# A change to a kernel

A Trainium2 kernel in raw Bass. Each change is traced through the code before it is run; then its result is given, and at the end why.

## The inputs

From the reference program:

~~~python
D_MODEL = 1024
BATCH = 1
SEQ = 512
DEPTH = 2
GDN_HEADS = 8
GDN_HEAD_DIM = 128
GDN_WIDTH = GDN_HEADS * GDN_HEAD_DIM
CONV_K = 4
GDN_CHUNK = 64
DSA_HEADS = 8
DSA_HEAD_DIM = 128
DSA_WIDTH = DSA_HEADS * DSA_HEAD_DIM
IDX_HEADS = 8
IDX_HEAD_DIM = 64
TOPK_MAX = 256
DSA_QBLK = 64
ROPE_THETA = 10000.0
FF_DIM = -(-8 * D_MODEL // (3 * 256)) * 256
NORM_EPS = 1e-6
IN_SIZES = (
    3 * GDN_WIDTH,
    GDN_WIDTH,
    GDN_HEADS,
    GDN_HEADS,
    3 * DSA_WIDTH,
    IDX_HEADS * IDX_HEAD_DIM,
    IDX_HEAD_DIM,
    IDX_HEADS,
    D_MODEL,
    D_MODEL,
)
IN_COLS = 3 * GDN_WIDTH + GDN_WIDTH + 2 * GDN_HEADS + 3 * DSA_WIDTH + IDX_HEADS * IDX_HEAD_DIM + IDX_HEAD_DIM + IDX_HEADS + 2 * D_MODEL
kernel_name = "hybrid_gdn_dsa_gated_block"
_drawn_inputs = setup_inputs
def setup_inputs(seed: int = 0) -> dict:
    key = jax.random.key(seed)
    ks = jax.random.split(key, 15)
    f32 = jnp.float32
    def normal(k, shape, scale):
        return jax.random.normal(k, shape, f32) * scale
    def gain(k, shape):
        return 1.0 + 0.02 * jax.random.normal(k, shape, f32)
    x = normal(ks[0], (BATCH, SEQ, D_MODEL), 1.0)
    norm_mix = gain(ks[1], (DEPTH, D_MODEL))
    w_in = normal(ks[2], (DEPTH, D_MODEL, IN_COLS), D_MODEL ** -0.5)
    conv_w = normal(ks[3], (DEPTH, CONV_K, 3 * GDN_WIDTH), CONV_K ** -0.5)
    a_log = jnp.log(jax.random.uniform(ks[4], (DEPTH, GDN_HEADS), f32, minval=1.0, maxval=16.0))
    dt = jnp.exp(jax.random.uniform(ks[5], (DEPTH, GDN_HEADS), f32, minval=math.log(1e-3), maxval=math.log(1e-1)))
    dt_bias = dt + jnp.log(-jnp.expm1(-dt))
    gdn_norm = gain(ks[6], (DEPTH, GDN_HEAD_DIM))
    w_out_gdn = normal(ks[7], (DEPTH, GDN_WIDTH, D_MODEL), GDN_WIDTH ** -0.5)
    w_out_dsa = normal(ks[8], (DEPTH, DSA_WIDTH, D_MODEL), DSA_WIDTH ** -0.5)
    w_o = normal(ks[9], (DEPTH, D_MODEL, D_MODEL), D_MODEL ** -0.5)
    norm_ffn = gain(ks[10], (DEPTH, D_MODEL))
    w_gate_up = normal(ks[11], (DEPTH, D_MODEL, 2 * FF_DIM), D_MODEL ** -0.5)
    w_down = normal(ks[12], (DEPTH, FF_DIM, D_MODEL), FF_DIM ** -0.5)
    norm_final = gain(ks[13], (D_MODEL,))
    return {"x": x, "norm_mix": norm_mix, "w_in": w_in, "conv_w": conv_w, "a_log": a_log,
            "dt_bias": dt_bias, "gdn_norm": gdn_norm, "w_out_gdn": w_out_gdn, "w_out_dsa": w_out_dsa,
            "w_o": w_o, "norm_ffn": norm_ffn, "w_gate_up": w_gate_up, "w_down": w_down,
            "norm_final": norm_final}
def setup_inputs(seed=0):
    import zlib
    import numpy as np
    out = dict(_drawn_inputs(seed))
    spreads = {}
    factors = {'gdn_norm': 4.998, 'norm_final': 7.504, 'norm_ffn': 3.983}
    for name, (base, spread) in spreads.items():
        noise = np.random.default_rng([zlib.crc32(name.encode()), seed]).standard_normal(out[name].shape)
        drawn = base * np.exp(spread * noise) if base else spread * noise
        out[name] = __import__('jax').numpy.asarray(drawn.astype(out[name].dtype))
    for name, factor in factors.items():
        out[name] = (out[name] * factor).astype(out[name].dtype)
    return out
~~~

## The kernel

This version passes the check below. Parts that the changes do not touch are left out, as marked.

~~~python
from contextlib import ExitStack
import numpy as np
import concourse.bass as bass
from concourse import mybir
P = 128
F32 = mybir.dt.float32
F32R = mybir.dt.float32r
ALU = mybir.AluOpType
ACT = mybir.ActivationFunctionType
DEPTH, SEQ, D = 2, 512, 1024
KD = D // P
NH, HD = 8, 128
NC = SEQ // P
# ... lines 14 to 30 left out
T_DOWN = KF
# ... lines 32 to 47 left out
V_DT = V_ALOG + NH
VECS = V_DT + NH
LEVELS = [1, 2, 4, 8, 16, 32, 64]
TOP = LEVELS[-1]
# ... lines 52 to 54 left out
M_ID, M_ONE, M_INCL, M_ABOVE, M_CNEG, M_BLOCK, M_ROW, M_LEVEL = 0, 1, 2, 3, 4, 5, 6, 7
# ... lines 56 to 59 left out
class Steps:
    def __init__(self, sem, names):
        self.sem, self.names = sem, names
        self.start = len(names) + 1
        self.at = {n: self.start + i + 1 for i, n in enumerate(names)}
        assert len(self.at) == len(names)
        self.cursor = 0
    def after(self, turn, name):
        return turn * len(self.names) + self.at[name]
    def done(self, turns):
        return turns * len(self.names) + self.start
    def step(self, name):
        assert self.names[self.cursor % len(self.names)] == name, (name, self.names[self.cursor % len(self.names)])
        self.cursor += 1
        return self.sem
def hybrid_trunk(nc, x_t, w_tiles, vecs_in, mats_in, rope_in, out_t):
    with ExitStack() as ctx:
        sem_of = lambda name: ctx.enter_context(nc.semaphore(name))
        base = 16512
        place = [base]
        def sb(name, shape, dt=F32, at=None):
            size = int(np.prod(shape)) * 4
            if at is None:
                at = place[0]
                place[0] += -(-size // 32) * 32
            return nc.alloc_sbuf_tensor_at(name, [P, *shape], dt, offset=at)
# ... lines 86 to 88 left out
        squares = sb("squares", [KD, SEQ], at=place[0])
# ... lines 90 to 96 left out
        vecs_all = sb("vecs_all", [DEPTH * VECS + KD])
        vec = sb("vec", [VECS])
# ... lines 99 to 111 left out
        rms_col = sb("rms_col", [3, NC])
# ... lines 113 to 116 left out
        X = -(-place[0] // 128) * 128
        def slot(k):
            return X + k * ROW
        squares_ffn = sb("squares_ffn", [KD, SEQ], at=slot(24))
        ident, ones = mats[:, M_ID, :], mats[:, M_ONE, :]
# ... lines 122 to 127 stand in the diff
        ixs = [sb(f"ixs_{j}", [SEQ], at=slot(43 + j)) for j in range(2)]
        irl = [sb(f"irl_{j}", [SEQ], at=slot(45 + j)) for j in range(2)]
        w_col = sb("w_col", [NC, IH], at=slot(47))
        ab_col = sb("ab_col", [NC, 16], at=slot(47) + 512)
        nxt = slot(10)
# ... lines 133 to 154 left out
        t_m_both = sb("t_m_both", [2 * NC, P], at=slot(50))
        tt_both = sb("tt_both", [2 * NC, P], at=nxt + 28 * ROW)
        t_m, tt = ([x[:, s * NC:(s + 1) * NC, :] for s in range(2)] for x in (t_m_both, tt_both))
        packed_rows = sb("packed_rows", [2 * NC, SB, SB], at=slot(50))
# ... lines 159 to 161 left out
        front0 = slot(8)
        dx0, dxs, dx1, dxt, rq, rk = (sb(n, [SEQ], at=front0 + j * ROW)
                                      for j, n in enumerate(("dx0", "dxs", "dx1", "dxt", "rq", "rk")))
        dv = sb("dv", [SEQ], at=slot(52))
        d_tanh = sb("d_tanh", [SEQ], at=slot(53))
        sg0 = slot(14)
# ... lines 168 to 174 left out
        oa_lo = sb("oa_lo", [NH, SEQ], F32R, at=slot(0))
# ... lines 176 to 184 left out
        mid_lo = sb("mid_lo", [KF, SEQ], F32R, at=slot(KF))
        f_tanh = [sb(f"f_tanh{j}", [SEQ], at=slot(2 * KF + j)) for j in range(2)]
        f_gate = [sb(f"f_gate{j}", [SEQ], at=slot(2 * KF + 2 + j)) for j in range(2)]
        f_mid = [sb(f"f_mid{j}", [SEQ], at=slot(2 * KF + 4 + j)) for j in range(2)]
        scale_ffn = sb("scale_ffn", [SEQ], at=slot(2 * KF + 6))
        bank = [ctx.enter_context(nc.psum_tensor(f"bank{b}", [P, SEQ], F32)) for b in range(8)]
# ... lines 191 to 224 left out
        def steps(name, names):
            made = Steps(sem_of(name), names)
            every_step[name.rsplit("_", 1)[1]].append(made)
            return made
        ks = range(KD)
# ... lines 230 to 232 left out
        FR = [(0, "z"), (0, "k"), (0, "q"), (1, "k"), (1, "q"), (0, "v"), (1, "v"), (1, "z")]
        MADE = {x: m for m, x in enumerate(FR)}
        CV = [m for m, (s, n) in enumerate(FR) if n != "z"]
        def two(*names):
            return [f"{n}{s}" for n in names for s in range(2)]
# ... lines 238 to 244 stand in the diff
        rms_p = steps("rms_pe", ["ss", "bc"])
        nrm_a = steps("ffnnorm_act", [n for m in ks for n in (f"hi{m}", f"sq{m}")] + ["sqrt"])
        nrm_v = steps("ffnnorm_dve", ["lo0", "lo1"] + [n for m in range(2, KD) for n in (f"sum{m - 1}", f"lo{m}")] + ["var", "rstd", "scale"])
        nrm_p = steps("ffnnorm_pe", ["ss", "bc"])
        IR = [(t, i) for t in TOPK_TILES for i in range(IH)]
# ... lines 250 to 271 left out
        gdn_v = steps("gdn_dve", two("at") + ["red0", "red1", "row", "zact0"] + [m for j in range(SB - 1) for m in (f"col{j}", f"inv{j + 1}")] + ["whole"]
# ... lines 273 to 284 left out
        split_a = steps("split_act", [f"{w}{k}" for w in "ab" for k in ks])
        split_v = steps("split_dve", [f"{w}{k}" for w in "ab" for k in ks])
        mrg_a = steps("merge_act", [m for j in range(2) for m in (f"g{j}", f"hi{j}")])
        mrg_v = steps("merge_dve", [m for j in range(2) for m in (f"g{j}", f"a{j}", f"b{j}", f"m{j}", f"lo{j}")])
        wo_v = steps("wo_dve", [f"h{m}" for m in ks])
        ffn_a = steps("ffn_act", two_of("tanh", "hi"))
# ... lines 291 to 297 stand in the diff
        def fill(early, levels, last, chunks_, tail):
            weight = dict(zip(STAGES[:STAGES.index("sub") + 1], early))
            weight["T0_"] = levels[0]
            for L in LOW:
                weight.update({f"P{L}_": levels[1], f"Y{L}_": 0, f"U{L}_": levels[2]})
            weight.update(zip((f"P{LV[-1]}_", "vt", f"U{LV[-1]}_"), last))
# ... lines 304 to 307 left out
        FILL_WEIGHT = {"mid": fill((12, 5, 4, 3, 3, 1, 19), (8, 9, 3), (4, 2, 6), (6, 6, 5, 4), (6, 4, 5, 11)),
                       "last": fill((8, 3, 2, 2, 1, 0, 13), (5, 5, 1), (2, 1, 3), (3, 3, 2, 1), (3, 8, 0, 0))}
# ... lines 310 to 312 left out
        def kind_of(i):
            return "last" if i == PAIRS - 1 else "mid"
        class Plan:
            def __init__(self, kind):
                tiles = 4 if kind == "last" else len(FR)
                weight = FILL_WEIGHT[kind]
                total = sum(weight[n] for n in SPOTS)
                upto = [round(tiles * 3 * KD * sum(weight[n] for n in SPOTS[:i + 1]) / total) for i in range(len(SPOTS))]
# ... lines 321 to 331 left out
        def _(sp):
            for k in range(0, KD, 2):
                sp.dma_start(h[:, k:k + 2, :], x_t[:, k:k + 2, :]).then_inc(s_x[k // 2], 16)
            sp.dma_start(mats[:, :2, :], mats_in[:, :2, :]).then_inc(s_first, 16)
            sp.dma_start(vecs_all[:], vecs_in).then_inc(s_first, 16)
            for u in range(HALVES):
                if u == RING:
                    sp.dma_start(mats[:, 2:, :], mats_in[:, 2:, :]).then_inc(s_in, 16)
                if u == 4:
                    sp.dma_start(rope[:], rope_in).then_inc(s_rope, 16)
                if u >= RING:
# ... lines 343 to 349 stand in the diff
        def _(pool):
            start_counts(pool, "pool")
            made = [0]
            def w_lo_through(u):
                while made[0] <= min(u, HALVES - 1):
                    j = made[0] % RING
                    pool.wait_ge(s_hi, made[0] + 1)
                    nc.gpsimd.tensor_tensor(w_lo[j][:], w_raw[j][:], w_hi[j][:].bitcast(F32), ALU.subtract).then_inc(s_lo, 1)
                    made[0] += 1
# ... lines 359 to 414 left out
            def xn_lo_of(turn):
                for k in POOL_LO:
                    pool.wait_ge(rms_a.sem, rms_a.after(turn, f"hi{k}"))
                    nc.gpsimd.tensor_tensor(xn_lo[:, k, :], sq[:, k, :], xn_hi[:, k, :].bitcast(F32), ALU.subtract).then_inc(rms_g.step(f"lo{k}"), 1)
            w_lo_through(3)
            for l in range(DEPTH):
                xn_lo_of(l)
                w_lo_after(l, T0_GDN + 8 - 1)
                for i in range(PAIRS - 1):
# ... lines 424 to 429 stand in the diff
            made = [0]
            def w_hi_through(u):
                while made[0] <= min(u, HALVES - 1):
                    j = made[0] % RING
                    act.wait_ge(landed[j], 16 * (made[0] // RING + 1))
                    nc.scalar.activation(w_hi[j][:], w_raw[j][:], ACT.Copy).then_inc(s_hi, 1)
                    made[0] += 1
# ... lines 437 to 440 left out
            def copy(dst, src, scale=1.0):
                return nc.scalar.activation(dst, src, ACT.Copy, scale=scale)
            def square(k):
                nc.scalar.activation(squares[:, k, :], h[:, k, :], ACT.Square).then_inc(rms_a.step(f"sq{k}"), 1)
            def rms_root(turn):
                act.wait_ge(rms_v.sem, rms_v.after(turn, "var"))
                nc.scalar.activation(rms_col[:, 1, :], rms_col[:, 0, :], ACT.Sqrt).then_inc(rms_a.step("sqrt"), 1)
            def rms_hi(turn):
                for k in ks:
                    act.wait_ge(rms_v.sem, rms_v.after(turn, f"y{k}"))
                    copy(xn_hi[:, k, :], sq[:, k, :]).then_inc(rms_a.step(f"hi{k}"), 1)
                    if turn and k == 2:
                        w_hi_after(turn - 1, TILES - 1)
            def swap(dst, src, block, rows):
                for b in range(0, rows, 2 * block):
                    nc.scalar.activation(dst[b:b + block, :], src[b + block:b + 2 * block, :], ACT.Copy)
                    last = nc.scalar.activation(dst[b + block:b + 2 * block, :], src[b:b + block, :], ACT.Copy)
                return last
            def index(l):
                for j in range(5):
# ... lines 461 to 464 left out
                    copy(ix0[j % 2][:], dense[j % 2][:]).then_inc(idx_a.step(f"x{j}"), 1)
                    swap(ixs[j % 2], dense[j % 2], IHD // 2, P if j < 4 else IHD).then_inc(idx_a.step(f"xs{j}"), 1)
                act.wait_ge(idx_v.sem, idx_v.after(l, "r4"))
                copy(ik[IHD:, :], ik[:IHD, :]).then_inc(idx_a.step("k2"), 1)
                act.wait_ge(idx_v.sem, idx_v.after(l, "abs"))
                nc.scalar.activation(small[:, 3, :], small[:, 2, :], ACT.Exp, scale=-1.0).then_inc(idx_a.step("exp_x"), 1)
                nc.scalar.activation(small[:, 9, 0:NH], vec[:, V_ALOG:V_ALOG + NH], ACT.Exp).then_inc(idx_a.step("exp_alog"), 1)
                nc.scalar.activation(small[:, 8, :].rearrange("p (c h) -> p c h", c=NC), ab_col[:, :, NH:], ACT.Exp, scale=-1.0).then_inc(idx_a.step("exp_b"), 1)
# ... lines 473 to 494 left out
            def front(l, i, m, during, split_next=True):
# ... lines 496 to 501 left out
                if n == "z":
# ... lines 503 to 506 left out
                    copy(z_raw[s][:], chunks(dense[j])).then_inc(front_a.step(f"raw{m}"), 1)
                else:
# ... lines 509 to 514 left out
                    copy(conv_acc[b][:], dense[j][:], scale=tap).then_inc(front_a.step(f"tap{m}"), 1)
            def front_tanh(l, i, m):
# ... lines 517 to 519 left out
                nc.scalar.activation(conv_tanh[b][:], conv_acc[b][:], ACT.Tanh, scale=0.5).then_inc(front_a.step(f"tanh{m}"), 1)
            def head_squares(l, i):
                t = l * PAIRS + i
                for s in range(2):
                    act.wait_ge(head_p.sem, head_p.after(t, f"kt{s}"))
                    for c in range(NC):
                        last = nc.scalar.activation(k_sq[s][:, c, :], chunks(bx[s])[:, c, :], ACT.Square, accum_out=rinv[:, s, 1, c:c + 1])
                    last.then_inc(head_a.step(f"sqk{s}"), 1)
            def head_gate(l, i, s):
                t = l * PAIRS + i
                act.wait_ge(head_p.sem, head_p.after(t, f"gb{s}"))
                for c in range(NC):
                    last = nc.scalar.activation(decay[s][:, c, :], chunks(by[s])[:, c, :], ACT.Relu, bias=hcol[:, s, 3, c:c + 1], scale=-1.0)
# ... lines 533 to 541 left out
            def gdn(l, i, tile_of):
# ... lines 543 to 568 left out
                for s in range(2):
                    act.wait_ge(gdn_p.sem, gdn_p.after(t, f"qt{s}"))
                    for c in range(NC):
                        last = nc.scalar.activation(k_b[s][:, c, :], chunks(by[s])[:, c, :], ACT.Square, accum_out=rinv[:, s, 0, c:c + 1])
# ... lines 573 to 588 left out
                for s in range(2):
                    act.wait_ge(gdn_p.sem, gdn_p.after(t, f"vt{s}"))
                    for c in range(NC):
                        last = copy(v_b[s][:, c, :], chunks(bx[s])[:, c, :], scale=hcol[:, s, 0, c:c + 1])
# ... lines 593 to 635 left out
            def dsa(l, hd, ahead):
# ... lines 637 to 639 left out
                def exps(q):
                    n = (q + 1) * P
                    act.wait_ge(dsa_v.sem, dsa_v.after(t, f"n{q}"))
                    nc.scalar.activation(s_m[q][:, :n], s_m[q][:, :n], ACT.Exp, bias=soft[:, 1, q:q + 1],
                                                   scale=HD ** -0.5, accum_out=soft[:, 2, q:q + 1]).then_inc(dsa_a.step(f"e{q}"), 1)
# ... lines 645 to 656 left out
                copy(o_b[:, hd, :], bank[7][:]).then_inc(dsa_a.step("o"), 1)
                if ahead:
                    dsa_front(l, hd + 1, 3)
            def merge_gate(l, i, jm):
# ... lines 661 to 665 left out
                nc.scalar.activation(m_g[jm][:], bank[3 * jm][:], ACT.Tanh, scale=0.5).then_inc(mrg_a.step(f"g{jm}"), 1)
            def merge(l, i):
                t = l * (KD // 2) + i
                for jm in range(2):
# ... lines 670 to 678 left out
                    copy(mg_hi[:, 2 * i + jm, :], m_m[jm][:]).then_inc(mrg_a.step(f"hi{jm}"), 1)
# ... lines 680 to 691 left out
            for l in range(DEPTH):
# ... lines 693 to 712 left out
                for w, src, dst in (("a", o_a, oa_hi), ("b", o_b, ob_hi)):
                    for k in ks:
# ... lines 715 to 720 left out
                        copy(dst[:, k, :], src[:, k, :]).then_inc(split_a.step(f"{w}{k}"), 1)
# ... lines 722 to 726 left out
                for m in ks:
# ... lines 728 to 731 left out
                    copy(xn_hi[:, m, :], h[:, m, :], scale=vec[:, V_FFN + m:V_FFN + m + 1]).then_inc(nrm_a.step(f"hi{m}"), 1)
                    nc.scalar.activation(squares_ffn[:, m, :], h[:, m, :], ACT.Square).then_inc(nrm_a.step(f"sq{m}"), 1)
                w_hi_after(l, T0_UP)
                act.wait_ge(nrm_v.sem, nrm_v.after(l, "var"))
                nc.scalar.activation(rms_col[:, 1, :], rms_col[:, 0, :], ACT.Sqrt).then_inc(nrm_a.step("sqrt"), 1)
                for i in range(KF // 2):
                    t = l * (KF // 2) + i
                    for j in range(2):
# ... lines 740 to 743 left out
                        nc.scalar.activation(f_tanh[j][:], f_gate[j][:], ACT.Tanh, scale=0.5).then_inc(ffn_a.step(f"tanh{j}"), 1)
                        tile_done(l, n + 1)
                        w_hi_after(l, n + 1)
                        act.wait_ge(ffn_v.sem, ffn_v.after(t, f"mid{j}"))
                        copy(mid_hi[:, 2 * i + j, :], f_mid[j][:]).then_inc(ffn_a.step(f"hi{j}"), 1)
                only_hi(l, T0_DOWN, T_DOWN - 2)
                last = T0_DOWN + T_DOWN - 1
# ... lines 751 to 759 stand in the diff
            V = nc.vector
            def tile_done(l, n):
                dve.wait_ge(s_tile, 2 * (l * TILES + n + 1))
            def tt_(out, a, b, op):
                return V.tensor_tensor(out, a, b, op)
            def stt(out, a, scalar, b, op0, op1):
# ... lines 766 to 775 stand in the diff
                dve.wait_ge(rms_a.sem, rms_a.after(turn, "sqrt"))
                V.reciprocal(rms_col[:, 2, :], rms_col[:, 1, :]).then_inc(rms_v.step("rstd"), 1)
                dve.wait_ge(rms_p.sem, rms_p.after(turn, "bc"))
            def rms(turn, gain0):
                stats(turn)
                for k in ks:
                    stt(sq[:, k, :], h[:, k, :], vec[:, gain0 + k:gain0 + k + 1], bank[3][:], ALU.mult, ALU.mult).then_inc(rms_v.step(f"y{k}"), 1)
                    if k in (1, 3, 5, 7):
                        mine = k if k == KD - 1 else k - 1
                        dve.wait_ge(rms_a.sem, rms_a.after(turn, f"hi{mine}"))
                        tt_(xn_lo[:, mine, :], sq[:, mine, :], xn_hi[:, mine, :].bitcast(F32), ALU.subtract).then_inc(rms_v.step(f"lo{mine}"), 1)
            def rotary(steps_, turn, out, x0, xs, cos, sin, names, rows=P):
                tt_(out, x0[:rows, :], cos[:rows], ALU.mult).then_inc(steps_.step(names[0]), 1)
                dve.wait_ge(steps_.sem, steps_.after(turn, names[0]))
                tt_(xs[:rows, :], xs[:rows, :], sin[:rows], ALU.mult).then_inc(steps_.step(names[1]), 1)
                dve.wait_ge(steps_.sem, steps_.after(turn, names[1]))
                tt_(out, out, xs[:rows, :], ALU.add).then_inc(steps_.step(names[2]), 1)
            def index(l):
# ... lines 794 to 806 left out
                tt_(ch(0), ab_col[:, :, :NH], dt, ALU.add).then_inc(idx_v.step("xa"), 1)
# ... lines 808 to 810 left out
                tt_(sm(2), sm(0), sm(1), ALU.max).then_inc(idx_v.step("abs"), 1)
                dve.wait_ge(idx_v.sem, idx_v.after(l, "abs"))
                dve.wait_ge(idx_a.sem, idx_a.after(l, "exp_x"))
                V.tensor_scalar(sm(4), sm(3), 1.0, None, ALU.add).then_inc(idx_v.step("u"), 1)
# ... lines 815 to 819 left out
                tt_(sm(12), sm(5), sm(6), ALU.add).then_inc(idx_v.step("den"), 1)
# ... lines 821 to 824 left out
                tt_(sm(7), sm(7), sm(6), ALU.add).then_inc(idx_v.step("lnm"), 1)
                dve.wait_ge(idx_v.sem, idx_v.after(l, "lnm"))
                tt_(sm(7), sm(7), sm(3), ALU.mult).then_inc(idx_v.step("lny"), 1)
                dve.wait_ge(idx_v.sem, idx_v.after(l, "lny"))
                tt_(sm(7), sm(7), sm(13), ALU.mult).then_inc(idx_v.step("log1p"), 1)
# ... lines 830 to 832 left out
                tt_(sm(7), sm(7), sm(1), ALU.add).then_inc(idx_v.step("soft"), 1)
                dve.wait_ge(idx_v.sem, idx_v.after(l, "soft"))
                ea = small[:, 9, :NH].unsqueeze(1).to_broadcast([P, NC, NH])
                stt(ch(14), ch(7), -1.0, ea, ALU.mult, ALU.mult).then_inc(idx_v.step("g"), 1)
                dve.wait_ge(idx_v.sem, idx_v.after(l, "g"))
                V.tensor_scalar(sm(8), sm(8), 1.0, None, ALU.add).then_inc(idx_v.step("b1"), 1)
# ... lines 839 to 846 left out
                tt_(sm(11), sm(10), bank[4][:, :32], ALU.subtract).then_inc(idx_v.step("togo"), 1)
# ... lines 848 to 860 left out
                for t in TOPK_TILES:
                    stt(left[t][:, t * P:], mats[:, M_CNEG, :], FILL / NEG, left[t][:, t * P:], ALU.mult, ALU.add).then_inc(idx_v.step(f"mask{t}"), 1)
# ... lines 863 to 933 left out
            def gdn(l, i, tile_of):
# ... lines 935 to 1005 left out
                for s in range(2):
                    dve.wait_ge(gdn_p.sem, gdn_p.after(t, f"U{L}_{s}"))
                    old = tt[s][:TOP, :, TOP:]
                    tt_(old, old, chunks(bz[s])[:TOP, :, TOP:], ALU.subtract).then_inc(gdn_v.step(f"U{L}_{s}"), 1)
                stages(f"U{L}_")
                for c in range(NC):
                    if c:
                        for s in range(2):
                            dve.wait_ge(gdn_p.sem, gdn_p.after(t, f"R{c}_{s}"))
                            tt_(v_b[s][:, c, :], v_b[s][:, c, :], chunks(by[s])[:, c, :], ALU.subtract).then_inc(gdn_v.step(f"R{c}_{s}"), 1)
# ... lines 1016 to 1032 left out
                stt(ocol[:], ocol[:], 4.0 / HD, rinv[:, :, 0, :], ALU.mult, ALU.add).then_inc(gdn_v.step("ovar"), 1)
# ... lines 1034 to 1041 left out
                for s in range(2):
                    tt_(o_s[s][:], chunks(bz[s]), over_free(ocol[:, s, :]), ALU.mult).then_inc(gdn_v.step(f"osc{s}"), 1)
# ... lines 1044 to 1048 left out
            def dsa_front(l, hd, m):
# ... lines 1050 to 1057 left out
                elif m == 3:
                    dve.wait_ge(dsa_fa.sem, dsa_fa.after(t, "ga"))
                    V.tensor_scalar(sg_a[:, hd, :], d_tanh[:], 0.5, 0.5, ALU.mult, ALU.add).then_inc(dsa_fv.step("ga"), 1)
            def dsa(l, hd, ahead):
                t = l * NH + hd
                dve.wait_ge(bias_v.sem, bias_v.done(l + 1))
                def row_max(q):
# ... lines 1065 to 1067 left out
                    V.tensor_copy(held[:, 1 + q:2 + q], ones[:, 0:1]).then_inc(dsa_v.step(f"go{q}"), 1)
                    V.tensor_tensor_reduce(
                        out=s_m[q][:, :n], in0=bank[3 + q][:, :n], in1=bias, scale=1.0, scalar=-3.0e38,
                        op0=ALU.add, op1=ALU.max, accum_out=soft[:, 0, q:q + 1]).then_inc(dsa_v.step(f"m{q}"), 1)
# ... lines 1072 to 1089 left out
            def merge(l, i):
                t = l * (KD // 2) + i
                for jm in range(2):
                    m, n = 2 * i + jm, T0_MERGE + 6 * i + 3 * jm
                    dve.wait_ge(mrg_a.sem, mrg_a.after(t, f"g{jm}"))
                    V.tensor_scalar(m_g[jm][:], m_g[jm][:], 0.5, 0.5, ALU.mult, ALU.add).then_inc(mrg_v.step(f"g{jm}"), 1)
                    tile_done(l, n + 1)
                    tt_(m_a[jm][:], bank[3 * jm + 1][:], sg_a[:, m, :], ALU.mult).then_inc(mrg_v.step(f"a{jm}"), 1)
                    dve.wait_ge(mrg_v.sem, mrg_v.after(t, f"a{jm}"))
                    tile_done(l, n + 2)
                    tt_(m_g[jm][:], bank[3 * jm + 2][:], m_g[jm][:], ALU.mult).then_inc(mrg_v.step(f"b{jm}"), 1)
                    dve.wait_ge(mrg_v.sem, mrg_v.after(t, f"b{jm}"))
                    dve.wait_ge(mrg_a.sem, mrg_a.after(t - 1, f"hi{jm}"))
                    tt_(m_m[jm][:], m_a[jm][:], m_g[jm][:], ALU.add).then_inc(mrg_v.step(f"m{jm}"), 1)
                    dve.wait_ge(mrg_v.sem, mrg_v.after(t, f"m{jm}"))
                    dve.wait_ge(mrg_a.sem, mrg_a.after(t, f"hi{jm}"))
# ... lines 1106 to 1112 stand in the diff
                dve.wait_ge(dn_v.sem, dn_v.done(l))
                V.tensor_copy(vec[:], vecs_all[:, VECS * l:VECS * (l + 1)]).then_inc(s_vec, 1)
                dve.wait_ge(s_vec, l + 1)
                rms(l, V_MIX)
                front_start(l, 0)
# ... lines 1118 to 1138 left out
                for w, hi, src, dst in (("a", oa_hi, o_a, oa_lo), ("b", ob_hi, o_b, ob_lo)):
                    for k in ks:
                        dve.wait_ge(split_a.sem, split_a.after(l, f"{w}{k}"))
                        tt_(dst[:, k, :], src[:, k, :], hi[:, k, :].bitcast(F32), ALU.subtract).then_inc(split_v.step(f"{w}{k}"), 1)
                for i in range(KD // 2):
                    merge(l, i)
                for m in ks:
                    tile_done(l, T0_WO + m)
                    tt_(h[:, m, :], h[:, m, :], bank[m % 4][:], ALU.add).then_inc(wo_v.step(f"h{m}"), 1)
                    if m >= 2:
                        dve.wait_ge(nrm_a.sem, nrm_a.after(l, f"sq{m - 1}"))
                        if m > 2:
                            dve.wait_ge(nrm_v.sem, nrm_v.after(l, f"sum{m - 2}"))
                        tt_(squares_ffn[:, 0, :], squares_ffn[:, 0, :], squares_ffn[:, m - 1, :], ALU.add).then_inc(nrm_v.step(f"sum{m - 1}"), 1)
                    dve.wait_ge(nrm_a.sem, nrm_a.after(l, f"hi{m}"))
                    dve.wait_ge(wo_v.sem, wo_v.after(l, f"h{m}"))
                    stt(xn_lo[:, m, :], h[:, m, :], vec[:, V_FFN + m:V_FFN + m + 1], xn_hi[:, m, :].bitcast(F32),
                        ALU.mult, ALU.subtract).then_inc(nrm_v.step(f"lo{m}"), 1)
                dve.wait_ge(nrm_p.sem, nrm_p.after(l, "ss"))
                V.tensor_scalar(rms_col[:, 0, :], bank[4][:, :NC], 1.0 / D, EPS, ALU.mult, ALU.add).then_inc(nrm_v.step("var"), 1)
                dve.wait_ge(nrm_a.sem, nrm_a.after(l, "sqrt"))
                V.reciprocal(rms_col[:, 2, :], rms_col[:, 1, :]).then_inc(nrm_v.step("rstd"), 1)
                dve.wait_ge(nrm_p.sem, nrm_p.after(l, "bc"))
                V.tensor_copy(scale_ffn[:], bank[5][:]).then_inc(nrm_v.step("scale"), 1)
                dve.wait_ge(nrm_v.sem, nrm_v.after(l, "scale"))
                for i in range(KF // 2):
                    t = l * (KF // 2) + i
                    for j in range(2):
                        one = 2 * i + j
                        tile_done(l, T0_UP + 4 * i + 2 * j)
                        tt_(f_gate[j][:], bank[2 * j][:], scale_ffn[:], ALU.mult).then_inc(ffn_v.step(f"g{j}"), 1)
                        dve.wait_ge(ffn_a.sem, ffn_a.after(t, f"tanh{j}"))
                        stt(f_gate[j][:], f_tanh[j][:], 1.0, f_gate[j][:], ALU.add, ALU.mult).then_inc(ffn_v.step(f"gate{j}"), 1)
                        tile_done(l, T0_UP + 4 * i + 2 * j + 1)
                        dve.wait_ge(ffn_a.sem, ffn_a.after(t - 1, f"hi{j}"))
                        tt_(f_mid[j][:], bank[2 * j + 1][:], scale_ffn[:], ALU.mult).then_inc(ffn_v.step(f"u{j}"), 1)
                        dve.wait_ge(ffn_v.sem, ffn_v.after(t, f"u{j}"))
                        stt(f_mid[j][:], f_gate[j][:], 0.5, f_mid[j][:], ALU.mult, ALU.mult).then_inc(ffn_v.step(f"mid{j}"), 1)
                        dve.wait_ge(ffn_v.sem, ffn_v.after(t, f"mid{j}"))
                        dve.wait_ge(ffn_a.sem, ffn_a.after(t, f"hi{j}"))
                        tt_(mid_lo[:, one, :], f_mid[j][:], mid_hi[:, one, :].bitcast(F32), ALU.subtract).then_inc(ffn_v.step(f"lo{j}"), 1)
                for m in ks:
                    if m < KD - 1:
                        dve.wait_ge(dn_p.sem, dn_p.after(l, f"m{m}"))
                    else:
                        dve.wait_ge(s_tile, 2 * (l + 1) * TILES)
# ... lines 1185 to 1195 stand in the diff
            def mm(out, lhsT, rhs, start=True, stop=True):
                return nc.tensor.matmul(out, lhsT, rhs, start=start, stop=stop)
            class Dense:
                def __init__(self, l, first, tiles, bank_free, x=None, x_ready=None, banks=dense):
                    self.banks = banks
# ... lines 1201 to 1205 left out
                def issue(self, count):
                    for n in range(self.n, min(self.n + count, self.products)):
# ... lines 1208 to 1217 left out
                        ins = mm(self.banks[m % len(self.banks)][:], w[u % RING][:, k % HALF, :], (lo if p == 2 else hi)[:, k, :],
                                 start=(k == 0 and p == 0), stop=(k == KD - 1 and p == 2))
                        if k % HALF == HALF - 1 and p == 2:
                            ins.then_inc(s_tile, 1)
                    self.n += count
                def finish(self):
                    self.issue(self.products - self.n)
            def stats(turn):
# ... lines 1226 to 1234 stand in the diff
            def xn_ready(turn, k, low):
                if not low:
                    pe.wait_ge(rms_a.sem, rms_a.after(turn, f"hi{k}"))
                elif k in POOL_LO:
                    pe.wait_ge(rms_g.sem, rms_g.after(turn, f"lo{k}"))
                else:
                    pe.wait_ge(rms_v.sem, rms_v.after(turn, f"lo{k}"))
            def spread(dst, col):
                for c in range(NC):
                    last = nc.tensor.transpose(chunks(dst)[:, c, :], col[:, c:c + 1].to_broadcast([P, P]), ident)
                return last
            def columns(dst, src):
                for c in range(NC):
                    last = nc.tensor.transpose(chunks(dst)[:, c, :], src[:, c, :], ident)
                return last
            def per_chunk(dst, lhsT, rhs):
                for c in range(NC):
                    last = mm(chunks(dst)[:, c, :], lhsT[:, c, :], rhs[:, c, :])
                return last
            def index(l, d):
# ... lines 1255 to 1266 left out
                mm(bank[4][:, 0:32], mats[:, M_INCL, :], small[:, 14, :])
                mm(bank[4][:, 32:64], ones, small[:, 14, :]).then_inc(idx_p.step("cum"), 1)
                pe.wait_ge(idx_a.sem, idx_a.after(l, "k2"))
                pe.wait_ge(idx_v.sem, idx_v.after(l, "togo"))
                for u, (t, i) in enumerate(IR):
# ... lines 1272 to 1278 left out
                    mm(bank[2 + u % 4][:, :n], iq[r:r + IHD, i // 2, t * P:(t + 1) * P], ik[r:r + IHD, :n]).then_inc(idx_p.step(f"lg{t}_{i}"), 1)
# ... lines 1280 to 1316 left out
            def head_gates(l, i):
                t = l * PAIRS + i
                pe.wait_ge(head_v.sem, head_v.after(t, "hcol"))
                for s in range(2):
                    spread(by[s], hcol[:, s, 3, :]).then_inc(head_p.step(f"gb{s}"), 1)
# ... lines 1322 to 1328 left out
            def gdn(l, i, d):
# ... lines 1330 to 1356 left out
                pe.wait_ge(gdn_v.sem, gdn_v.after(t, "row"))
# ... lines 1358 to 1395 left out
                for s in range(2):
# ... lines 1397 to 1399 left out
                    for c in range(NC):
                        last = mm(chunks(by[s])[:TOP, c, :TOP], mt[L % 2][s][:TOP, c, TOP:], t_m[s][:TOP, c, :TOP])
# ... lines 1402 to 1408 left out
                for s in range(2):
# ... lines 1410 to 1412 left out
                    for c in range(NC):
                        last = mm(chunks(bz[s])[:TOP, c, TOP:], p1[s][TOP:, c, :TOP], tt[s][TOP:, c, TOP:])
# ... lines 1415 to 1451 left out
            def dsa(l, hd, d, last_head=False):
# ... lines 1453 to 1464 left out
                for q in qt4:
                    pe.wait_ge(dsa_v.sem, dsa_v.after(t, f"p{q}"))
                    for b in range(q + 1):
                        last = nc.tensor.transpose(chunks(bank[3 + q])[:, b, :], s_m[q][:, b * P:(b + 1) * P], ident)
# ... lines 1469 to 1471 left out
                    for b in range(q + 1):
                        last = mm(chunks(bank[7])[:, q, :], v_tok[:, b, :], p_t[q][:, b, :], b == 0, b == q)
# ... lines 1474 to 1479 left out
            for l in range(DEPTH):
# ... lines 1481 to 1492 left out
                def merge(i):
# ... lines 1494 to 1505 left out
                    def x_ready(m, k, low):
                        if i == 0 and m in (1, 2):
                            made = split_v if low else split_a
                            pe.wait_ge(made.sem, made.after(l, f"{' ab'[m]}{k}"))
# ... lines 1510 to 1524 left out
                def merged_ready(m, k, low):
                    if m == 0:
                        made = mrg_v if low else mrg_a
                        pe.wait_ge(made.sem, made.after(l * (KD // 2) + k // 2, f"{'lo' if low else 'hi'}{k % 2}"))
                Dense(l, T0_WO, KD, wo_bank_free, lambda m: (mg_hi, mg_lo), merged_ready, bank[:4]).finish()
                def up(i):
# ... lines 1531 to 1535 left out
                    def x_ready(m, k, low):
                        if i == 0 and m == 0:
                            made = nrm_v if low else nrm_a
                            pe.wait_ge(made.sem, made.after(l, f"{'lo' if low else 'hi'}{k}"))
# ... lines 1540 to 1542 left out
                for tk in range(NC):
                    tokens = slice(tk * P, (tk + 1) * P)
                    if tk == 0:
                        pe.wait_ge(nrm_v.sem, nrm_v.after(l, f"sum{KD - 2}"))
                        pe.wait_ge(nrm_a.sem, nrm_a.after(l, f"sq{KD - 1}"))
                    mm(bank[4][:, tk:tk + 1], squares_ffn[:, 0, tokens], ones[:, 0:1], True, False)
                    last = mm(bank[4][:, tk:tk + 1], squares_ffn[:, KD - 1, tokens], ones[:, 0:1], False, True)
                last.then_inc(nrm_p.step("ss"), 1)
                first_up.issue(2 * KD)
                pe.wait_ge(nrm_v.sem, nrm_v.after(l, "rstd"))
                spread(bank[5], rms_col[:, 2, :]).then_inc(nrm_p.step("bc"), 1)
# ... lines 1554 to 1556 left out
                def down_products(m, kk, start=False, stop=False):
# ... lines 1558 to 1561 left out
                    mm(bank[m][:], w_hi[j][:, r, :], mid_hi[:, kk, :], start, False)
                    mm(bank[m][:], w_hi[j][:, r, :], mid_lo[:, kk, :], False, False)
                    ins = mm(bank[m][:], w_lo[j][:, r, :], mid_hi[:, kk, :], False, stop)
# ... lines 1565 to 1568 left out
                for kk in range(KF - 2):
                    for m in ks:
                        if kk == 0 and m < 4:
                            pe.wait_ge(ffn_v.sem, ffn_v.after((l + 1) * (KF // 2) - 1, ("g0", "u0", "g1", "u1")[m]))
# ... lines 1573 to 1575 left out
                for m in range(lead):
                    down_products(m, KF - 2)
                for m in ks:
                    down_products(m, KF - 1, stop=True)
                    if m + lead < KD:
# ... lines 1581 to 1586 stand in the diff
        parts.append(norm_mix[l].reshape(KD, P).T)
        parts.append(norm_ffn[l].reshape(KD, P).T)
        taps = conv_w[l].reshape(CONV, 3, NH, HD)
        parts.append(taps.transpose(3, 2, 1, 0).reshape(P, NH * 3 * CONV))
        parts.append(gdn_norm[l].reshape(P, 1))
# ... lines 1592 to 1595 left out
def weight_tiles(w_in, w_out_gdn, w_out_dsa, w_o, w_gate_up, w_down):
    def cut(w):
        return w.reshape(KD, P, -1, P).transpose(2, 1, 0, 3)
    def padded(*parts):
        w = np.zeros((D, P), np.float32)
        w[:, :sum(p.shape[1] for p in parts)] = np.concatenate(parts, 1)
# ... lines 1602 to 1604 left out
    for l in range(DEPTH):
# ... lines 1606 to 1659 left out
~~~

## The check

Each version is built for the chip and then run in the instruction-level simulator with its race detector on. The run must end, and the outputs must be finite and agree with the reference within bounds. A version can fail by a data race, a semaphore race, a deadlock, NaN or inf, wrong values, a read of memory that it has not written, or a refusal by the build. The simulator fills memory that was never written with NaN and refuses most reads of bytes that still belong to an earlier tile.

## Change 1, to the kernel above

~~~diff
--- before.py
+++ after.py
@@ -122,6 +122,8 @@
         cos_a, sin_a, cos_i, sin_i = (rope[:, j, :] for j in range(4))
         sq = sb("normalised", [KD, SEQ], at=slot(0))
         o_a = sb("o_a", [NH, SEQ], at=slot(0))
+        gained = sb("gained", [KD, SEQ], at=slot(24))
+        row_copy = sb("row_copy", [SEQ], at=slot(32))
         iq = sb("iq", [4, SEQ], at=slot(36))
         ik = sb("ik", [SEQ], at=slot(40))
         ix0 = [sb(f"ix0_{j}", [SEQ], at=slot(41 + j)) for j in range(2)]
@@ -238,7 +240,7 @@
         def two_of(*names):
             return [f"{n}{j}" for j in range(2) for n in names]
         rms_a = steps("rms_act", [f"sq{k}" for k in ks] + ["sqrt"] + [f"hi{k}" for k in ks])
-        rms_v = steps("rms_dve", [f"sum{k}" for k in range(1, KD - 2)] + [f"sum{KD - 1}", "var", "rstd", "y0", "y1"]
+        rms_v = steps("rms_dve", [f"sum{k}" for k in range(1, KD - 2)] + ["var", "rstd", "y0", "y1"]
                       + ["lo0", "y2", "y3", "lo2", "y4", "y5", "lo4", "y6", "y7", "lo7"])
         POOL_LO = (1, 3, 5, 6)
         rms_g = steps("rms_pool", [f"lo{k}" for k in POOL_LO])
@@ -291,7 +293,11 @@
         ffn_v = steps("ffn_dve", two_of("g", "gate", "u", "mid", "lo"))
         dn_p = steps("down_pe", [f"m{m}" for m in ks[:-1]])
         dn_v = steps("down_dve", [f"h{m}" for m in ks])
-        fin_v = steps("final_dve", [f"y{k}" for k in ks])
+        FIN_POOL = (2, 5)
+        fin_v = steps("final_dve", [f"y{k}" for k in ks if k not in FIN_POOL])
+        fin_g = steps("final_pool", [f"y{k}" for k in FIN_POOL])
+        fin_a = steps("final_act", [f"g{k}" for k in ks] + ["row"])
+        fin_p = steps("final_pe", ["row"])
         def start_counts(eng, name):
             for x in every_step[name]:
                 eng.sem_inc(x.sem, x.start)
@@ -343,7 +349,8 @@
                     sp.wait_ge(s_tile, u - RING + 1)
                 sp.dma_start(w_raw[u % RING][:], w_tiles[u]).then_inc(landed[u % RING], 16)
             for k in ks:
-                sp.wait_ge(fin_v.sem, fin_v.after(0, f"y{k}"))
+                made = fin_g if k in FIN_POOL else fin_v
+                sp.wait_ge(made.sem, made.after(0, f"y{k}"))
                 sp.dma_start(out_t[:, k, :], sq[:, k, :]).then_inc(s_out, 16)
             sp.wait_ge(s_out, 16 * KD)
         @block.gpsimd
@@ -424,6 +431,9 @@
                     gdn(l, i, T0_GDN + 8 + 8 * i)
                 gdn(l, PAIRS - 1, T0_DSA)
                 w_lo_through(2 * (l + 1) * TILES + 1)
+            for k in FIN_POOL:
+                pool.wait_ge(fin_a.sem, fin_a.after(0, "row"))
+                nc.gpsimd.tensor_tensor(sq[:, k, :], gained[:, k, :], row_copy[:], ALU.mult).then_inc(fin_g.step(f"y{k}"), 1)
         @block.scalar
         def _(act):
             start_counts(act, "act")
@@ -751,9 +761,15 @@
                 for m in ks:
                     act.wait_ge(dn_v.sem, dn_v.after(l, f"h{m}"))
                     square(m)
+                    if l == DEPTH - 1 and m < KD - 1:
+                        copy(gained[:, m, :], h[:, m, :], scale=vecs_all[:, DEPTH * VECS + m:DEPTH * VECS + m + 1]).then_inc(fin_a.step(f"g{m}"), 1)
                 rms_root(l + 1)
                 tile_done(l, last - 1)
                 w_hi_after(l, last - 1)
+            m = KD - 1
+            copy(gained[:, m, :], h[:, m, :], scale=vecs_all[:, DEPTH * VECS + m:DEPTH * VECS + m + 1]).then_inc(fin_a.step(f"g{m}"), 1)
+            act.wait_ge(fin_p.sem, fin_p.after(0, "row"))
+            copy(row_copy[:], bank[4][:]).then_inc(fin_a.step("row"), 1)
         @block.vector
         def _(dve):
             start_counts(dve, "dve")
@@ -766,10 +782,9 @@
                 return V.scalar_tensor_tensor(out=out, in0=a, scalar=scalar, in1=b, op0=op0, op1=op1)
             def sum_squares(turn, k):
                 dve.wait_ge(rms_a.sem, rms_a.after(turn, f"sq{k}"))
-                if 1 < k < KD - 1:
+                if k > 1:
                     dve.wait_ge(rms_v.sem, rms_v.after(turn, f"sum{k - 1}"))
-                into = KD - 2 if k == KD - 1 else 0
-                tt_(squares[:, into, :], squares[:, into, :], squares[:, k, :], ALU.add).then_inc(rms_v.step(f"sum{k}"), 1)
+                tt_(squares[:, 0, :], squares[:, 0, :], squares[:, k, :], ALU.add).then_inc(rms_v.step(f"sum{k}"), 1)
             def stats(turn):
                 dve.wait_ge(rms_p.sem, rms_p.after(turn, "ss"))
                 V.tensor_scalar(rms_col[:, 0, :], bank[2][:, :NC], 1.0 / D, EPS, ALU.mult, ALU.add).then_inc(rms_v.step("var"), 1)
@@ -1106,7 +1121,7 @@
                     tt_(mg_lo[:, m, :], m_m[jm][:], mg_hi[:, m, :].bitcast(F32), ALU.subtract).then_inc(mrg_v.step(f"lo{jm}"), 1)
                     dve.wait_ge(mrg_v.sem, mrg_v.after(t, f"lo{jm}"))
             V.memset(eps_col[:, 0:1], EPS).then_inc(s_eps, 1)
-            for k in (*range(1, KD - 2), KD - 1):
+            for k in range(1, KD - 2):
                 sum_squares(0, k)
             dve.wait_ge(s_first, 32)
             for l in range(DEPTH):
@@ -1185,11 +1200,11 @@
                     tt_(h[:, m, :], h[:, m, :], bank[m][:], ALU.add).then_inc(dn_v.step(f"h{m}"), 1)
                     if 2 <= m < KD - 1:
                         sum_squares(l + 1, m - 1)
-                sum_squares(l + 1, KD - 1)
             stats(DEPTH)
             for k in ks:
-                g0 = DEPTH * VECS + k
-                stt(sq[:, k, :], h[:, k, :], vecs_all[:, g0:g0 + 1], bank[3][:], ALU.mult, ALU.mult).then_inc(fin_v.step(f"y{k}"), 1)
+                if k not in FIN_POOL:
+                    dve.wait_ge(fin_a.sem, fin_a.after(0, f"g{k}"))
+                    tt_(sq[:, k, :], gained[:, k, :], bank[3][:], ALU.mult).then_inc(fin_v.step(f"y{k}"), 1)
         @block.tensor
         def _(pe):
             start_counts(pe, "pe")
@@ -1226,9 +1241,10 @@
                 pe.wait_ge(rms_v.sem, rms_v.after(turn, f"sum{KD - 3}"))
                 for tk in range(NC):
                     mm(bank[2][:, tk:tk + 1], squares[:, 0, tk * P:(tk + 1) * P], ones[:, 0:1], tk == 0, False)
-                pe.wait_ge(rms_v.sem, rms_v.after(turn, f"sum{KD - 1}"))
-                for tk in range(NC):
-                    last = mm(bank[2][:, tk:tk + 1], squares[:, KD - 2, tk * P:(tk + 1) * P], ones[:, 0:1], False, tk == NC - 1)
+                for k in (KD - 2, KD - 1):
+                    pe.wait_ge(rms_a.sem, rms_a.after(turn, f"sq{k}"))
+                    for tk in range(NC):
+                        last = mm(bank[2][:, tk:tk + 1], squares[:, k, tk * P:(tk + 1) * P], ones[:, 0:1], False, k == KD - 1 and tk == NC - 1)
                 last.then_inc(rms_p.step("ss"), 1)
                 pe.wait_ge(rms_v.sem, rms_v.after(turn, "rstd"))
                 spread(bank[3], rms_col[:, 2, :]).then_inc(rms_p.step("bc"), 1)
@@ -1581,6 +1597,7 @@
                         down_products(m + lead, KF - 2)
                 pe.wait_ge(dn_v.sem, dn_v.after(l, "h3"))
                 stats(l + 1)
+            spread(bank[4], rms_col[:, 2, :]).then_inc(fin_p.step("row"), 1)
 def layer_vectors(norm_mix, norm_ffn, conv_w, gdn_norm, a_log, dt_bias, norm_final):
     parts = []
     for l in range(DEPTH):
~~~

### Trace

1. Hunks in order.
 - Memory: `gained` [8, 512] at slot(24), so slots 24 to 31; `row_copy` at slot(32).
 - `rms_v` loses the name `sum7`.
 - `fin_v` loses y2 and y5; new counters `fin_g` (pool), `fin_a` (g0..g7, row) and `fin_p` (row).
 - SP picks `fin_g` or `fin_v` per k before each output DMA.
 - Pool: two products into sq[2] and sq[5] after its layer loop.
 - ACT: copies g0..g6 inside the last layer's squares loop, then g7 and a copy of bank 4 into `row_copy` after the layer loop.
 - DVE `sum_squares`: every sum goes into plane 0.
 - DVE start loop: sums 1..5 only.
 - DVE end of layer: `sum_squares(l + 1, KD - 1)` goes; the final products read `gained`.
 - PE `stats`: planes 6 and 7 of `squares` enter bank 2 directly.
 - PE end: a second `spread`, into bank 4.

2. Do the DVE step names still match? The list is now sum1..sum5, var, rstd, y0, and so on. Turn 0: `for k in range(1, KD - 2)` gives k=1..5. Later turns: `if 2 <= m < KD - 1` gives m=2..6, so sum1..sum5. At m=7 nothing is issued, and `stats` then steps var and rstd. The cursor agrees for turns 0, 1 and 2; turn 2 ends at rstd, because the final products use other counters. No printed line still waits for `rms_v` `sum7`; `sum{KD - 2}` belongs to `nrm_v`, a different object. Lines left out might name it, and nothing printed indicates that.

3. Is the sum right? Sum1 adds plane 1 into 0 after sq1. Sums 2 to 5 each wait for the previous sum and for their own sq. That sq0 has also landed follows from ACT's one ordered count. Plane 0 then holds planes 0 to 5. PE adds plane 0, then 6, then 7, into bank[2][:, 0:4]: eight planes, each once.

4. Flags in bank 2. The start flag is set only at k=0, tk=0. It clears the bits of the whole bank, and columns 1 to 3 find clear bits and overwrite, as the Trainium skill describes for one first matmul per bank. Planes 6 and 7 find the bits set and add. Stop is set only at plane 7, tk=3. The order of groups is right.

5. Does PE see finished planes? It waits for `sum5`, then `rms_a.after(turn, "sq6")` and `"sq7"`. ACT writes those planes and increments the same names on the writing instruction. The removed DVE add was the former reader of plane 7; its wait for sq7 went with it. What else relied on that? DVE `var` waits for `ss`, and PE reaches `ss` only after sq7, so DVE still follows sq7.

6. Overwriting of `squares`. It is placed at `place[0]` without advancing it, so the next tensor placed, in hidden lines 90 to 96, aliases it; its name cannot be seen. The normalised operands, the visible writes that follow, all come after `bc`, hence after `ss`, hence after the last read of planes 6 and 7. The next squares come a layer later.

7. Are slots 24 to 32 free when ACT writes them? FF_DIM is 2816, so KF=22 and `mid_lo` covers slots 22 to 43. Plane g0 lies on `mid_lo[:, 2, :]`, g7 on `[:, 9, :]`, `row_copy` on `[:, 10, :]`. PE reads `mid_lo[:, kk, :]` in `down_products`. Could bank 7 still need kk=2 when h0 is done? `for kk in range(KF - 2)` takes kk=0..19 for all eight m before anything else; only kk=20 and 21 are staggered by `lead`. dn_p m0 is raised no earlier than m=0's product at kk=21, since DVE reads bank 0 on it. Matmuls complete in program order, so all reads of kk 2..10 precede m0, then DVE h0, then ACT's `dn_v` wait, then g0. The DVE writes of `mid_lo` precede those reads through the waits that fed PE. So the order closes at `act.wait_ge(dn_v.sem, dn_v.after(l, f"h{m}"))`.

8. Other users of these slots: `squares_ffn` (24 to 31) was read before `nrm_p` ss, long before. f_tanh begins at slot 44. `sq` occupies 0 to 7 and does not touch `gained`. The attention tiles are finished by the last FFN.

9. ACT operands. `copy(..., scale=vecs_all[:, 2*VECS + m : ...])` is a [128,1] scale; `vecs_all` has DEPTH * VECS + KD columns, so m=7 is the last one. Who fills it? SP's DMA on `s_first`. DVE waits `dve.wait_ge(s_first, 32)` before its layers, and ACT has waited for DVE's h{m}, so the DMA is ordered before the read. h[:, 7, :] for g7 was covered by the wait for h7 inside the loop. Step order on ACT is g0..g6, g7, row, which matches the list.

10. Bank 4. At the end it holds m=4's down product, which DVE adds into h4. PE explicitly waits only for h3 before `stats`. Does the new `spread(bank[4], ...)` overtake the read of bank 4? `stats` waits for sq7, ACT makes sq7 after h7, and DVE's h7 follows h4 in a strict FIFO. Bank 4 is read before PE writes it. `rms_col[:, 2, :]` is ready by the `rstd` wait inside `stats`, and nothing rewrites it. The spread carries fp_row, ACT waits for `fin_p` row, and only then reads bank 4. DVE meanwhile reads bank 3, a different bank. Also the dropped sum7 wait on PE: for the next layer's banks the same sq7 path covers h4 to h7.

11. Final products. DVE y0 waits for `bc` (in `stats`) and fin_a g0, then multiplies `gained[:, 0, :]` by bank 3: one PSUM input, legal. The middle trip y4 waits for g4; y7 for g7. The steps y0, y1, y3, y4, y6, y7 match the shortened list.
 Pool waits for fin_a row, the ninth step after the start count, so all g's and `row_copy` have landed; all its operands are SBUF fp32. It writes sq[2] and sq[5], disjoint from DVE's planes. Those bytes may alias the high half of mid, whose location is hidden; every PE product precedes `fin_p` row in any case.

12. SP: k=2 and 5 wait on `fin_g`, the rest on `fin_v`, and the incrementing engine matches each. Eight DMAs still make 16 * KD.

13. A cycle? ACT: sq7, then rms_root waits for var. DVE var waits for ss; PE ss needs sum5, sq6 and sq7. DVE then waits for sqrt, PE for rstd, DVE for bc and then g0..g7. ACT's g7 stands behind rms_root and `tile_done(l, last - 1)`, whose matmuls PE has already issued before `stats`. `fin_p` row needs only PE's own progress. The chain ends everywhere. Suffixes "pool", "act", "pe" select the start counts; "pool" is already used by `rms_g`.

14. Values: (h * gain) * rstd replaces h * gain * rstd, with fp32 roundings only.

15. Weighing: no fault found. The riskiest new access is g0 over `mid_lo[:, 2, :]` while the down products finish; the complete kk loop up to 19, followed by the h{m} wait, closes it. Next is the bank 4 spread, closed by the sq7 wait in `stats`. What remains is the hidden aliasing around `squares` and any hidden use of `sum7`. The forecast is a pass.

Verdict before the run: it passes the check (chance of passing: 90 in 100).

### Result

The version passed the check. It also gave the right result on a Trainium2 chip.

## Why change 1 passed

A near version failed with a data race:

~~~text
PsumBankConflict: PSUM bank conflict (core 0): DVE READ(bank3) and the earlier Activation READ(bank3) both use PSUM bank 3, partitions 0-31, and nothing orders them: the earlier instruction is Activation instruction #1969 and engine DVE is only synchronized with Activation instructions through #1967.
Prior Instruction I-7201 : ACT Activation wait:S[rms_pe]>=9 out=[dt.float32@row_copy_105_set:[[512, 128], [1, 512]]] in=[dt.float32@bank3_set:[[512, 128], [1, 512]], 0, 1, 0] func=ActivationFunctionType.Copy  update:S[final_act]++1
[cut]
~~~

From that version to this one:

~~~diff
--- before.py
+++ after.py
@@ -298,4 +298,5 @@
         fin_g = steps("final_pool", [f"y{k}" for k in FIN_POOL])
         fin_a = steps("final_act", [f"g{k}" for k in ks] + ["row"])
+        fin_p = steps("final_pe", ["row"])
         def start_counts(eng, name):
             for x in every_step[name]:
@@ -768,6 +769,6 @@
             m = KD - 1
             copy(gained[:, m, :], h[:, m, :], scale=vecs_all[:, DEPTH * VECS + m:DEPTH * VECS + m + 1]).then_inc(fin_a.step(f"g{m}"), 1)
-            act.wait_ge(rms_p.sem, rms_p.after(DEPTH, "bc"))
-            copy(row_copy[:], bank[3][:]).then_inc(fin_a.step("row"), 1)
+            act.wait_ge(fin_p.sem, fin_p.after(0, "row"))
+            copy(row_copy[:], bank[4][:]).then_inc(fin_a.step("row"), 1)
         @block.vector
         def _(dve):
@@ -1597,4 +1598,5 @@
                 pe.wait_ge(dn_v.sem, dn_v.after(l, "h3"))
                 stats(l + 1)
+            spread(bank[4], rms_col[:, 2, :]).then_inc(fin_p.step("row"), 1)
 def layer_vectors(norm_mix, norm_ffn, conv_w, gdn_norm, a_log, dt_bias, norm_final):
     parts = []
~~~

The easiest place to break is the rstd row, which two engines need at the same time. DVE's final products read `bank[3][:]`, while ACT must copy the same row into `row_copy` for Pool, which cannot read PSUM. Here PE makes a second copy, `spread(bank[4], rms_col[:, 2, :])`, and ACT waits on `fin_p` before `copy(row_copy[:], bank[4][:])`. The two readers therefore use different banks.

In the near version ACT waited for `rms_p.after(DEPTH, "bc")`, which is 2*2 + 5 = 9, the message's `S[rms_pe]>=9`, and copied `bank[3][:]`. The named earlier instruction, #1969, is that copy, with output `row_copy`. DVE was synchronized only through #1967. The DVE read of bank 3 is likely a final product: `bc` releases both engines, and a product waits for ACT only up to `g{k}`, never for `row`.

The rule comes from the message and from the Trainium skill's PSUM page: two engines on one bank and quadrant at once collide, two reads included. No chip run of the near version is shown; by that page it would risk `PSUM_COLLISION`. In the kernel before the change, DVE alone made the final products from bank 3, and ACT had no final copy.

Overwriting bank 4 is safe: PE's `stats` waits for `sq7`, which follows `h7` and so DVE's `h4`.

The trace in hindsight. The forecast was right. Step 10 decided it: ACT reads bank 4 and "DVE meanwhile reads bank 3, a different bank". Step 15 gives first place to `mid_lo` and second to the bank 4 spread, and does not name the shared read of bank 3 as the danger that the spread removes.

Two wordings are loose: step 13 has DVE wait for g0..g7, but it never waits for g2 or g5, as step 11 lists, and step 10's `fp_row` is the `row` step of `fin_p`. Recounted: KF = 22; `gained` lies over `mid_lo` planes 2 to 9 and `row_copy` over plane 10; `row` is the ninth `fin_a` step; eight output DMAs remain.

Steps 6, 7 and 11 rest partly on left-out lines: the aliases of `squares`, the increment of `dn_p`, and the place of `mid_hi`. The pass settles for the tested run the doubts about hidden aliases and a hidden wait for `sum7`.

To carry over. When a change gives a second engine its own read of a PSUM row that another engine is reading, check that a wait orders the two reads or that each has its own bank, because two reads collide too. When a spare bank is used for this, follow the waits from its last reader to the new write.
